# Extra matmuls between the expert slots of the main loop, aimed at unused columns of the output accumulator

A Trainium2 kernel in raw Bass, reviewed for correctness before it was run.

## The reference

~~~python
import jax, jax.numpy as jnp
from jax import lax
import numpy as np
D_MODEL = 1024
BATCH = 1
SEQ = 256
DEPTH = 2
N_EVEN = (DEPTH + 1) // 2
N_ODD = DEPTH // 2
ROPE_THETA = 10000.0
NORM_EPS = 1e-6
MLA_HEADS = 8
MLA_Q_LORA = 384
MLA_KV_LORA = 256
MLA_NOPE = 64
MLA_ROPE = 32
MLA_V = 64
ATTN_Q_BLOCK = 128
MOBA_HEADS = 8
MOBA_HEAD_DIM = 64
MOBA_BLOCK = 256
MOBA_TOPK = 3
MOBA_Q_CHUNK = 32
MOBA_QKV = 3 * MOBA_HEADS * MOBA_HEAD_DIM
SPLIT_POINTS = (MLA_Q_LORA, MLA_Q_LORA + MLA_KV_LORA, MLA_Q_LORA + MLA_KV_LORA + MLA_ROPE)
D_IN_PROJ = MLA_Q_LORA + MLA_KV_LORA + MLA_ROPE + MOBA_QKV
D_MIX = MLA_HEADS * MLA_V + MOBA_HEADS * MOBA_HEAD_DIM
CONV_WIDTH = 31
PEER_HEADS = 8
PEER_N_KEYS = 128
PEER_N_EXPERTS = PEER_N_KEYS * PEER_N_KEYS
PEER_D_KEY = 256
PEER_D_HALF = PEER_D_KEY // 2
PEER_TOPK = 16
PEER_TOKEN_CHUNK = 128
kernel_name = "hybrid_mla_moba_conformer_peer"
def rms_norm(x, g):
    xf = x.astype(jnp.float32)
    y = xf * lax.rsqrt(jnp.mean(xf * xf, axis=-1, keepdims=True) + NORM_EPS)
    return (y * g.astype(jnp.float32)).astype(x.dtype)
def layer_norm(x, g, b):
    xf = x.astype(jnp.float32)
    mu = jnp.mean(xf, axis=-1, keepdims=True)
    var = jnp.mean(jnp.square(xf - mu), axis=-1, keepdims=True)
    y = (xf - mu) * lax.rsqrt(var + NORM_EPS)
    return (y * g.astype(jnp.float32) + b.astype(jnp.float32)).astype(x.dtype)
def rope_angles(positions, dim):
    inv = 1.0 / (ROPE_THETA ** (jnp.arange(0, dim, 2, dtype=jnp.float32) / dim))
    ang = positions.astype(jnp.float32)[..., None] * inv
    return jnp.cos(ang), jnp.sin(ang)
def apply_rope(x, cos, sin):
    d2 = x.shape[-1] // 2
    x1, x2 = x[..., :d2], x[..., d2:]
    c = cos[:, :, None, :].astype(x.dtype)
    s = sin[:, :, None, :].astype(x.dtype)
    return jnp.concatenate([x1 * c - x2 * s, x2 * c + x1 * s], axis=-1)
def causal_attention_swept(q, k, v, scale):
    B, S, H, dk = q.shape
    nq = S // ATTN_Q_BLOCK
    qb = q.reshape(B, nq, ATTN_Q_BLOCK, H, dk).transpose(1, 0, 2, 3, 4)
    kpos = jnp.arange(S)
    def one_block(args):
        i, qi = args
        s = jnp.einsum('bqhd,bkhd->bhqk', qi, k, preferred_element_type=jnp.float32) * scale
        qpos = i * ATTN_Q_BLOCK + jnp.arange(ATTN_Q_BLOCK)
        s = jnp.where(kpos[None, :] <= qpos[:, None], s, -jnp.inf)
        p = jax.nn.softmax(s, axis=-1).astype(v.dtype)
        return jnp.einsum('bhqk,bkhd->bqhd', p, v)
    o = lax.map(one_block, (jnp.arange(nq), qb))
    return o.transpose(1, 0, 2, 3, 4).reshape(B, S, H, v.shape[-1])
def moba_attention(q, k, v):
    B, S, H, d = q.shape
    nb = -(-S // MOBA_BLOCK)
    pad = nb * MOBA_BLOCK - S
    kp = jnp.pad(k, ((0, 0), (0, pad), (0, 0), (0, 0)))
    vp = jnp.pad(v, ((0, 0), (0, pad), (0, 0), (0, 0)))
    k_blocks = kp.reshape(B, nb, MOBA_BLOCK, H, d).transpose(0, 3, 1, 2, 4)
    v_blocks = vp.reshape(B, nb, MOBA_BLOCK, H, d).transpose(0, 3, 1, 2, 4)
    counts = jnp.minimum(MOBA_BLOCK, S - jnp.arange(nb) * MOBA_BLOCK).astype(jnp.float32)
    k_mean = (k_blocks.astype(jnp.float32).sum(axis=3) / counts[None, None, :, None]).astype(k.dtype)
    topk = min(MOBA_TOPK, nb)
    scale = d ** -0.5
    nc = S // MOBA_Q_CHUNK
    qc = q.reshape(B, nc, MOBA_Q_CHUNK, H, d).transpose(1, 0, 2, 3, 4)
    bidx = jnp.arange(B)[:, None, None, None]
    hidx = jnp.arange(H)[None, :, None, None]
    blk_ids = jnp.arange(nb)
    def one_chunk(args):
        c, qi = args
        qpos = c * MOBA_Q_CHUNK + jnp.arange(MOBA_Q_CHUNK)
        own = (c * MOBA_Q_CHUNK) // MOBA_BLOCK
        gate = jnp.einsum('bqhd,bhnd->bhqn', qi, k_mean, preferred_element_type=jnp.float32)
        gate = jnp.where(blk_ids < own, gate, -jnp.inf)
        _, sel = lax.top_k(gate, topk)
        slot_ok = jnp.arange(topk) < own
        kg = k_blocks[bidx, hidx, sel]
        vg = v_blocks[bidx, hidx, sel]
        s_sel = jnp.einsum('bqhd,bhqjkd->bhqjk', qi, kg, preferred_element_type=jnp.float32) * scale
        s_sel = jnp.where(slot_ok[None, None, None, :, None], s_sel, -jnp.inf)
        ko = lax.dynamic_slice_in_dim(k_blocks, own, 1, axis=2)[:, :, 0]
        vo = lax.dynamic_slice_in_dim(v_blocks, own, 1, axis=2)[:, :, 0]
        s_own = jnp.einsum('bqhd,bhkd->bhqk', qi, ko, preferred_element_type=jnp.float32) * scale
        kpos_own = own * MOBA_BLOCK + jnp.arange(MOBA_BLOCK)
        s_own = jnp.where(kpos_own[None, :] <= qpos[:, None], s_own, -jnp.inf)
        s_all = jnp.concatenate([s_sel.reshape(B, H, MOBA_Q_CHUNK, topk * MOBA_BLOCK), s_own], axis=-1)
        p = jax.nn.softmax(s_all, axis=-1).astype(v.dtype)
        p_sel = p[..., :topk * MOBA_BLOCK].reshape(B, H, MOBA_Q_CHUNK, topk, MOBA_BLOCK)
        p_own = p[..., topk * MOBA_BLOCK:]
        return (jnp.einsum('bhqjk,bhqjkd->bqhd', p_sel, vg)
                + jnp.einsum('bhqk,bhkd->bqhd', p_own, vo))
    o = lax.map(one_chunk, (jnp.arange(nc), qc))
    return o.transpose(1, 0, 2, 3, 4).reshape(B, S, H, d)
def hybrid_attention(hn, w_in, q_norm, w_uq, kv_norm, w_ukv, w_out, cos_r, sin_r, cos_m, sin_m):
    B, S, _ = hn.shape
    proj = hn @ w_in
    c_q, c_kv, k_rope, moba_qkv = jnp.split(proj, SPLIT_POINTS, axis=-1)
    q = (rms_norm(c_q, q_norm) @ w_uq).reshape(B, S, MLA_HEADS, MLA_NOPE + MLA_ROPE)
    q_nope, q_pe = q[..., :MLA_NOPE], q[..., MLA_NOPE:]
    q_pe = apply_rope(q_pe, cos_r, sin_r)
    kv = (rms_norm(c_kv, kv_norm) @ w_ukv).reshape(B, S, MLA_HEADS, MLA_NOPE + MLA_V)
    k_nope, v_mla = kv[..., :MLA_NOPE], kv[..., MLA_NOPE:]
    k_pe = apply_rope(k_rope[:, :, None, :], cos_r, sin_r)
    q_full = jnp.concatenate([q_nope, q_pe], axis=-1)
    k_full = jnp.concatenate([k_nope, jnp.broadcast_to(k_pe, (B, S, MLA_HEADS, MLA_ROPE))], axis=-1)
    o_mla = causal_attention_swept(q_full, k_full, v_mla, (MLA_NOPE + MLA_ROPE) ** -0.5)
    mq, mk, mv = jnp.split(moba_qkv, 3, axis=-1)
    mq = apply_rope(mq.reshape(B, S, MOBA_HEADS, MOBA_HEAD_DIM), cos_m, sin_m)
    mk = apply_rope(mk.reshape(B, S, MOBA_HEADS, MOBA_HEAD_DIM), cos_m, sin_m)
    mv = mv.reshape(B, S, MOBA_HEADS, MOBA_HEAD_DIM)
    o_moba = moba_attention(mq, mk, mv)
    o = jnp.concatenate([o_mla.reshape(B, S, MLA_HEADS * MLA_V),
                         o_moba.reshape(B, S, MOBA_HEADS * MOBA_HEAD_DIM)], axis=-1)
    return o @ w_out
def conformer_conv(hn, w_in, b_in, w_dw, b_dw, ln_g, ln_b, w_out, b_out):
    a = hn @ w_in + b_in
    u, gate = jnp.split(a, 2, axis=-1)
    u = u * jax.nn.sigmoid(gate)
    u = lax.conv_general_dilated(u, w_dw[:, None, :], window_strides=(1,),
                                 padding=((CONV_WIDTH - 1, 0),),
                                 dimension_numbers=('NWC', 'WIO', 'NWC'),
                                 feature_group_count=D_MODEL) + b_dw
    u = jax.nn.silu(layer_norm(u, ln_g, ln_b))
    return u @ w_out + b_out
def peer_ffn(hn, w_q, subkeys, u_tab, v_tab):
    B, S, D = hn.shape
    T = B * S
    xt = hn.reshape(T // PEER_TOKEN_CHUNK, PEER_TOKEN_CHUNK, D)
    def one_chunk(xc):
        q = (xc @ w_q).reshape(PEER_TOKEN_CHUNK, PEER_HEADS, 2, PEER_D_HALF)
        s = jnp.einsum('thcd,hcnd->thcn', q, subkeys, preferred_element_type=jnp.float32)
        s_top, i_top = lax.top_k(s, PEER_TOPK)
        cand = s_top[:, :, 0, :, None] + s_top[:, :, 1, None, :]
        cand_idx = i_top[:, :, 0, :, None] * PEER_N_KEYS + i_top[:, :, 1, None, :]
        best, pos = lax.top_k(cand.reshape(PEER_TOKEN_CHUNK, PEER_HEADS, PEER_TOPK * PEER_TOPK), PEER_TOPK)
        idx = jnp.take_along_axis(cand_idx.reshape(PEER_TOKEN_CHUNK, PEER_HEADS, PEER_TOPK * PEER_TOPK), pos, axis=-1)
        g = jax.nn.softmax(best, axis=-1)
        u = u_tab[idx]
        act = jax.nn.gelu(jnp.einsum('td,thkd->thk', xc, u), approximate=False)
        v = v_tab[idx]
        return jnp.einsum('thk,thkd->td', (g * act).astype(v_tab.dtype), v)
    return lax.map(one_chunk, xt).reshape(B, S, D)
def setup_inputs(seed: int = 0) -> dict:
    key = jax.random.key(seed)
    ks = jax.random.split(key, 24)
    f32 = jnp.float32
    def nrm(k, shape, scale):
        return jax.random.normal(k, shape, f32) * scale
    def gain(k, shape):
        return 1.0 + 0.02 * jax.random.normal(k, shape, f32)
    x = jax.random.normal(ks[0], (BATCH, SEQ, D_MODEL), f32)
    offset = jax.random.randint(ks[1], (BATCH, 1), 0, 4096, dtype=jnp.int32)
    positions = offset + jnp.arange(SEQ, dtype=jnp.int32)[None, :]
    return {
        "x": x,
        "positions": positions,
        "norm_mix": gain(ks[2], (DEPTH, D_MODEL)),
        "norm_ffn": gain(ks[3], (DEPTH, D_MODEL)),
        "norm_final": gain(ks[4], (D_MODEL,)),
        "attn_w_in": nrm(ks[5], (N_EVEN, D_MODEL, D_IN_PROJ), D_MODEL ** -0.5),
        "mla_q_norm": gain(ks[6], (N_EVEN, MLA_Q_LORA)),
        "mla_w_uq": nrm(ks[7], (N_EVEN, MLA_Q_LORA, MLA_HEADS * (MLA_NOPE + MLA_ROPE)), MLA_Q_LORA ** -0.5),
        "mla_kv_norm": gain(ks[8], (N_EVEN, MLA_KV_LORA)),
        "mla_w_ukv": nrm(ks[9], (N_EVEN, MLA_KV_LORA, MLA_HEADS * (MLA_NOPE + MLA_V)), MLA_KV_LORA ** -0.5),
        "attn_w_out": nrm(ks[10], (N_EVEN, D_MIX, D_MODEL), 0.5 * D_MIX ** -0.5),
        "conv_w_in": nrm(ks[11], (N_ODD, D_MODEL, 2 * D_MODEL), D_MODEL ** -0.5),
        "conv_b_in": nrm(ks[12], (N_ODD, 2 * D_MODEL), 0.01),
        "conv_w_dw": nrm(ks[13], (N_ODD, CONV_WIDTH, D_MODEL), CONV_WIDTH ** -0.5),
        "conv_b_dw": nrm(ks[14], (N_ODD, D_MODEL), 0.01),
        "conv_ln_g": gain(ks[15], (N_ODD, D_MODEL)),
        "conv_ln_b": nrm(ks[16], (N_ODD, D_MODEL), 0.01),
        "conv_w_out": nrm(ks[17], (N_ODD, D_MODEL, D_MODEL), 0.5 * D_MODEL ** -0.5),
        "conv_b_out": nrm(ks[18], (N_ODD, D_MODEL), 0.01),
        "peer_w_q": nrm(ks[19], (DEPTH, D_MODEL, PEER_HEADS * PEER_D_KEY), D_MODEL ** -0.5),
        "peer_subkeys": nrm(ks[20], (DEPTH, PEER_HEADS, 2, PEER_N_KEYS, PEER_D_HALF), PEER_D_HALF ** -0.5),
        "peer_u": nrm(ks[21], (DEPTH, PEER_N_EXPERTS, D_MODEL), D_MODEL ** -0.5),
        "peer_v": nrm(ks[22], (DEPTH, PEER_N_EXPERTS, D_MODEL), 0.5 * PEER_HEADS ** -0.5),
    }
def reference(x, positions, norm_mix, norm_ffn, norm_final, attn_w_in, mla_q_norm, mla_w_uq,
              mla_kv_norm, mla_w_ukv, attn_w_out, conv_w_in, conv_b_in, conv_w_dw, conv_b_dw,
              conv_ln_g, conv_ln_b, conv_w_out, conv_b_out, peer_w_q, peer_subkeys, peer_u, peer_v):
    cos_r, sin_r = rope_angles(positions, MLA_ROPE)
    cos_m, sin_m = rope_angles(positions, MOBA_HEAD_DIM)
    h = x
    for layer in range(DEPTH):
        hn = rms_norm(h, norm_mix[layer])
        i = layer // 2
        if layer % 2 == 0:
            mix = hybrid_attention(hn, attn_w_in[i], mla_q_norm[i], mla_w_uq[i], mla_kv_norm[i],
                                   mla_w_ukv[i], attn_w_out[i], cos_r, sin_r, cos_m, sin_m)
        else:
            mix = conformer_conv(hn, conv_w_in[i], conv_b_in[i], conv_w_dw[i], conv_b_dw[i],
                                 conv_ln_g[i], conv_ln_b[i], conv_w_out[i], conv_b_out[i])
        h = h + mix
        h = h + peer_ffn(rms_norm(h, norm_ffn[layer]), peer_w_q[layer], peer_subkeys[layer],
                         peer_u[layer], peer_v[layer])
    return rms_norm(h, norm_final)
_drawn_inputs = setup_inputs
def setup_inputs(seed=0):
    import zlib
    import numpy as np
    out = dict(_drawn_inputs(seed))
    spreads = {}
    factors = {'norm_mix': 4.478,
     'norm_ffn': 12.89,
     'norm_final': 8.263,
     'mla_q_norm': 8.0,
     'mla_kv_norm': 8.0,
     'conv_b_in': 35.354,
     'conv_b_dw': 25.738,
     'conv_ln_g': 27.892,
     'conv_ln_b': 54.053,
     'conv_b_out': 20.115}
    for name, (base, spread) in spreads.items():
        noise = np.random.default_rng([zlib.crc32(name.encode()), seed]).standard_normal(out[name].shape)
        drawn = base * np.exp(spread * noise) if base else spread * noise
        out[name] = __import__('jax').numpy.asarray(drawn.astype(out[name].dtype))
    for name, factor in factors.items():
        out[name] = (out[name] * factor).astype(out[name].dtype)
    return out
~~~

## The kernel before

This version passed the check below.

Parts that the change does not touch are left out, as marked.

~~~python
from contextlib import ExitStack
import numpy as np
import concourse.bass as bass
from concourse import mybir
P = 128
SEQ, D = 256, 1024
TILES = SEQ // P
KD = D // P
LAYERS = 2
EPS = 1e-6
THETA = 10000.0
HEADS = 8
Q_LORA, KV_LORA, NOPE, ROPE, VD = 384, 256, 64, 32, 64
QK = NOPE + ROPE
HD = 64
MOBA = HEADS * HD
OFF_KV, OFF_ROPE = Q_LORA, Q_LORA + KV_LORA
OFF_MQ = OFF_ROPE + ROPE
OFF_MK, OFF_MV = OFF_MQ + MOBA, OFF_MQ + 2 * MOBA
D_IN = OFF_MQ + 3 * MOBA
NQ = HEADS * QK
TAPS = 31
KEYS, TOPK, HALF = 128, 16, 128
EXPERTS = KEYS * KEYS
NF = ROPE // 2 + HD // 2
PHASES = LAYERS * TILES
CHUNK = 512
PROJ_CHUNKS = [(n, min(CHUNK, D_IN - n)) for n in range(0, D_IN, CHUNK)]
ATTN_HEADS = 2 * HEADS
QT = 32
QUAD = P // QT
GROUPS = P // QT
PER_GROUP = HEADS // QUAD
ROUNDS = GROUPS * PER_GROUP
GROUP_SLOTS = PER_GROUP * TOPK
SLOTS = GROUPS * GROUP_SLOTS
ALL_SLOTS = PHASES * SLOTS
RING = 7
WTS = 4
DQ = D // QUAD
C_MIX = 0
C_BIN = C_MIX + LAYERS * KD
C_BDW = C_BIN + 2 * KD
C_LNG = C_BDW + KD
C_LNB = C_LNG + KD
C_QN = C_LNB + KD
C_KVN = C_QN + Q_LORA // P
C_TAPS = C_KVN + KV_LORA // P
COLS = C_TAPS + KD * TAPS
K_ID, K_IOTA = 0, P
K_INV = K_IOTA + TOPK
K_ID32 = K_INV + NF
KCOLS = K_ID32 + QT
N_PROJ, N_NORM = 5, 4
N_ROW = 2
J_C, J_U, J_KV, J_MQT, J_HEAD = 0, 2, 4, 6, 12
J_QT, J_KT = (6, 8), (8, 10)
J_OT = J_HEAD + 3 * ATTN_HEADS
PAIRS = ATTN_HEADS // 2
J_OT2 = J_HEAD + 3 * PAIRS
J_W = J_OT2 + 2
N_MIX = J_W + 2
J_GLU, J_ACC, J_Z, J_CW = 2, 2 + KD, 4 + KD, 6 + KD
N_CONV = J_CW + 2
SECOND = 3000
FIRST_PARTS, WARM_UP, BUSY_SLOTS = 4, 14, 10
PROJ_AT = [0, SECOND]
OUT_AT = SECOND + 7
N_MOBA = 2
MIX_AT = [N_PROJ, N_PROJ + J_OT - N_MOBA + N_NORM - N_ROW + 4]
HEAD_AT = [MIX_AT[0] + J_HEAD - N_MOBA, MIX_AT[1] + J_HEAD]
MOBA_AT = [SECOND + 4, MIX_AT[1] + J_MQT]
NORM_AT = [MIX_AT[0] + J_OT - N_MOBA - N_ROW, MIX_AT[1] + N_MIX]
PROJ_JOB = [[2, 3, 4, SECOND + 2, SECOND + 3],
            [NORM_AT[0] + N_NORM + 3, NORM_AT[0] + N_NORM + 1, NORM_AT[0] + N_NORM, NORM_AT[0] + N_NORM + 2, SECOND + 6]]
WIN_AT = [3, 1, 0, 2]
CONV_AT = [NORM_AT[1] + N_NORM, NORM_AT[1] + 2 * N_NORM + N_CONV]
NORM_AT += [CONV_AT[0] + N_CONV, CONV_AT[1] + N_CONV]
NORM_AT.append(NORM_AT[PHASES - 1] + N_NORM)
BANKS = 3
PEER = 6000
Q_BANK, T_BANK, S_BANK = PEER, PEER + 1000, PEER + 2000
Q_TURN0, T_TURN0, S_TURN0 = 5, 5, 5
EARLY_Q, EARLY_T, EARLY_S = Q_BANK + Q_TURN0, T_BANK + T_TURN0, S_BANK + S_TURN0
TAPS_JOB = [EARLY_Q + 2 + t + (t + 2) * HEADS for t in range(TILES)]
FIRST_REP = 6
# ... lines 87 to 104 left out
HEAD_ORDER = [(4, 5, 6, 7, 0, 1, 2, 3), (2, 5, 3, 1, 4, 7, 6, 0), (0, 1, 2, 3, 4, 5, 6, 7), (7, 5, 0, 1, 2, 3, 4, 6)]
AGAIN = (HEADS + 4, HEADS + 5)
STREAM, LAST_PHASE = 2 * HEADS, (PHASES - 1) * HEADS
KEPT = HEADS - 2
# ... lines 109 to 120 left out
HEAD_W = KD * 2 * HALF + 2 * KEYS
HEAD_K = KD * 2 * HALF
SPARE_KV, SPARE_PROJ = HEAD_W - 2 * D, HEAD_W - OFF_MV
CIN_PLACE = (3, 2, 0, 1)
OUT_HEADS = [2, 4, 6, 8, 10, 12, 14]
PAIR_HEADS = [(0, 1), (2, 3), (4, 5), (6, 7), (8, 10), (9, 11), (12, 14), (13, 15)]
PAIR_SLOT = [32 + 6 * q for q in range(PAIRS)]
GLU_ORDER = [0, 1, 2, 6, 7, 5, 3, 4]
GLU_SLOT = [6 + 4 * i for i in range(KD)]
TAPS_FROM, TAPS_TO = 21, 78
DVE_TAPS = [(c, k) for some in ((0, 1, 2), (3, 4)) for k in range(TAPS) for c in some]
PE_TAPS = [(c, k) for c in (6, 7, 5) for k in range(TAPS)]
PE_TAPS_FROM, PE_TAPS_TO = 29, 75
DIAGS = 4
REP_SLOTS = {1: 24, 2: 40, 3: 70}
NORM_SLOT = [94, 95, 95]
FINAL_SLOT, FINAL_ROWS_SLOT = 92, 108
# ... lines 138 to 143 left out
REST_SLOT = [3, 6, 9, 12, 15, 19, 25, 29]
# ... lines 145 to 152 left out
def build(nc, x_in, pos_in, cols_in, const_in, mask_in, w_in, w_uq, w_ukv, w_out, c_in, c_out, c_bout,
          heads_in, gains_in, table, out):
    f32, bf16, i32, u32 = mybir.dt.float32, mybir.dt.bfloat16, mybir.dt.int32, mybir.dt.uint32
    ALU, ACT, AX = mybir.AluOpType, mybir.ActivationFunctionType, mybir.AxisListType
    ctx = ExitStack()
    with ctx:
        def sb(name, words, dt=f32):
            return ctx.enter_context(nc.sbuf_tensor(name, [P, words], dt))
        def sem(name):
            return ctx.enter_context(nc.semaphore(name))
# ... lines 163 to 208 left out
        MK, VA = HEADS * P, HEADS * P + MOBA
# ... lines 210 to 229 left out
        uT = part["uT"].rearrange("p (c t) -> p c t", c=KD)
        acc = part["acc"].rearrange("p (c t) -> p c t", c=KD)
        cbias = part["acc"]
        v = part["v"]
        sig = [v[:, i * P:(i + 1) * P] for i in range(2)]
        diag = [v[:, (2 + i) * P:(3 + i) * P] for i in range(DIAGS)]
        qq = sb("qq", 4 * P)
        q_t, q_T = qq[:, 0:2 * P], qq[:, 2 * P:4 * P]
        eq = sb("eq", 4 * P)
        cand = eq[:, 0:2 * KEYS]
        junk = eq[:, :].bitcast(bf16)
        top = sb("top", 2 * TOPK)
        topi = sb("topi", 2 * TOPK, u32)
        topf = sb("topf", 2 * TOPK)
        best = sb("best", TOPK)
        pos = sb("pos", TOPK, u32)
        pos2 = sb("pos2", 2 * TOPK, u32)
        sel = sb("sel", 2 * TOPK)
        idx = [sb(f"idx{i}", TOPK, u32) for i in range(2)]
        nbest = sb("nbest", 1)
        e_g = sb("e_g", TOPK)
        e_sum = sb("e_sum", 1)
        e_inv = sb("e_inv", 1)
        gident = sb("gident", TOPK * QT)
        dot = sb("dot", TOPK)
        gel = sb("gel", TOPK)
        wts = sb("wts", WTS * QT)
        inv = wts[:, 0:NF]
        small = sb("small", 16)
        ends = sb("ends", 2, u32)
        posi, posf = sel[:, 0:TILES].bitcast(i32), sel[:, TILES:2 * TILES]
        rnorm = sb("rnorm", TILES)
        warm = sb("warm", 1)
        ones = sb("ones", P)
        hidden, turned = gident[:, 2 * P:3 * P], [gident[:, 3 * P:4 * P], wts[:, :]]
        rows, rinv = part["sums"][:, 0:ATTN_HEADS], part["sums"][:, ATTN_HEADS:2 * ATTN_HEADS]
        nmax = small[:, 14:16]
        uq_room, ukv_room = part["uq"], part["ukv"]
        proj_room = [part[f"proj{t}"][:, 0:HEAD_W] for t in range(TILES)]
        tile_room = arena[:, at_tiles:at_tiles + HEAD_W]
        at_acc = conv_size["cin"] + conv_size["cout"] + conv_size["uT"]
        acc_room = arena[:, at_acc:at_acc + HEAD_W]
        again_room = [arena[:, conv_size["cin"] + i * HEAD_W:conv_size["cin"] + (i + 1) * HEAD_W] for i in range(2)]
        early_room = [head2, head, proj_room[1], proj_room[0]]
        early_scores = gident[:, 2 * KEYS:4 * KEYS]
        half_w, split_keys = [part["pp"], part["qT"]], o[:, D - 2 * KEYS:D]
        first_room = [None, proj_room[0], head, tile_room, head2, uq_room, ukv_room, proj_room[1]]
        next_room = [ukv_room, proj_room[0], proj_room[1], uq_room, again_room[0], again_room[1], head, head2]
        stream = [acc_room, head, head2]
        last_room = [head, head2] + [kept[:, i * HEAD_W:(i + 1) * HEAD_W] for i in range(KEPT)]
        first_parts = [3, 1, 1, 2, 0, 1, 1, 1]
        quad_room = [early_room, first_room[0:QUAD]]
        def weights_in(room, k):
            if room is None:
                return half_w[k // (KD // 2)][:, k % (KD // 2) * 2 * HALF:(k % (KD // 2) + 1) * 2 * HALF]
            return room[:, k * 2 * HALF:(k + 1) * 2 * HALF]
        def keys_in_room(room, c):
            if room is None:
                return split_keys[:, c * KEYS:(c + 1) * KEYS]
            return room[:, HEAD_K + c * KEYS:HEAD_K + (c + 1) * KEYS]
        def room_of(H):
            p, h = divmod(H, HEADS)
            if p == 0:
                return first_room[h]
            if p == 1:
                return next_room[h]
            return stream[stream_room(H)] if streamed(H) else last_room[h]
        quarter_gain, same_row, last_rows = xns[:, 0:DQ], rep[:, 0:P], hT[:, 0:DQ]
        squares, square_sum = hT[:, DQ:2 * DQ], hT[:, 2 * DQ:2 * DQ + 1]
        ypsum = ctx.enter_context(nc.psum_tensor("ypsum", [P, D], f32))
        qpsum = ctx.enter_context(nc.psum_tensor("qpsum", [P, CHUNK], f32))
        tpsum = ctx.enter_context(nc.psum_tensor("tpsum", [P, CHUNK], f32))
        spsum = ctx.enter_context(nc.psum_tensor("spsum", [P, CHUNK], f32))
        banks = [ctx.enter_context(nc.psum_tensor(f"bank{b}", [P, CHUNK], f32)) for b in range(BANKS)]
        banks += [qpsum, tpsum, spsum]
        def y_of(G, j):
            return ypsum[j * QT:(j + 1) * QT, G % 2 * CHUNK:G % 2 * CHUNK + DQ]
        ident_in, cols_loaded, consts_in = sem("ident_in"), sem("cols_loaded"), sem("consts_in")
        early_in = sem("early_in")
        first_in = [sem(f"first_in{H}") for H in range(HEADS)]
        x_loaded = [sem(f"x_loaded{t}") for t in range(TILES)]
        win_in = [sem(f"win_in{n}") for n in range(len(PROJ_CHUNKS))]
        win_part_in = [sem(f"win_part_in{i}") for i in range(FIRST_PARTS - 1)]
        uq_in, ukv_in, wout_in = sem("uq_in"), sem("ukv_in"), sem("wout_in")
        again_in = [sem(f"again_in{i}") for i in range(2)]
        stream_in = [sem(f"stream_in{i}") for i in range(3)]
        kept_in = sem("kept_in")
        gain_in = sem("gain_in")
        cin_in = [sem(f"cin_in{j}") for j in range(4)]
        cout_a_in, cout_b_in, cbias_in = sem("cout_a_in"), sem("cout_b_in"), sem("cbias_in")
        out_sent = sem("out_sent")
        bank_full = [sem(f"bank_full{b}") for b in range(2 * BANKS)]
        bank_free = [sem(f"bank_free{b}") for b in range(2 * BANKS)]
        dve_step, act_step = sem("dve_step"), sem("act_step")
        rnorm_ready, hn_ready, xn_ready, ones_ready = sem("rnorm_ready"), sem("hn_ready"), sem("xn_ready"), sem("ones_ready")
        cn_ready, rope_ready, qpe_ready = sem("cn_ready"), sem("rope_ready"), sem("qpe_ready")
        max_ready, weights_ready, out_ready = sem("max_ready"), sem("weights_ready"), sem("out_ready")
        o_ready, x_mixed = sem("o_ready"), sem("x_mixed")
        half_mixed, half_squared = sem("half_mixed"), sem("half_squared")
        tap_ready, tap_used = sem("tap_ready"), sem("tap_used")
        sig_ready, acc_ready, z_ready = sem("sig_ready"), sem("acc_ready"), sem("z_ready")
        cout_taken = sem("cout_taken")
        routed, ends_ready, last_u_in = sem("routed"), sem("ends_ready"), sem("last_u_in")
        best_ready, exp_ready, gates_ready = sem("best_ready"), sem("exp_ready"), sem("gates_ready")
        dot_ready, wts_ready = sem("dot_ready"), sem("wts_ready")
        ring_free, settled = sem("ring_free"), sem("settled")
        row_in = [sem(f"row_in{b}") for b in range(RING)]
        same_ready, squares_ready, sums_ready, last_ready = sem("same_ready"), sem("squares_ready"), sem("sums_ready"), sem("last_ready")
        y_taken, final_ready, id_ready = sem("y_taken"), sem("final_ready"), sem("id_ready")
        def full(eng, j):
            eng.wait_ge(bank_full[bank_no(j)], turn_no(j) + 1)
        def emptied(eng, j):
            eng.wait_ge(bank_free[bank_no(j)], turn_no(j) + 1)
        def bank_of(eng, j):
            if turn_no(j):
                eng.wait_ge(bank_free[bank_no(j)], turn_no(j))
            return banks[bank_no(j)]
        def held(eng, signal, count):
            if count > 0:
                eng.wait_ge(signal, count)
        def settle(eng):
            eng.sem_inc(settled, 1)
        class Own:
            def __init__(self, eng, signal):
                self.eng, self.sem, self.n = eng, signal, 0
            def did(self, ins):
                ins.then_inc(self.sem, 1)
                self.n += 1
            def wait(self, back=0):
                self.eng.wait_ge(self.sem, self.n - back)
            def then(self, ins):
                self.did(ins)
                self.wait()
        def out_half(t, i):
            return (t + i) % 2
        block = ctx.enter_context(nc.Block())
        @block.sync
        def _(sp):
            sp.dma_start(xt(0), x_in[0:P, :]).then_inc(x_loaded[0], 16)
            sp.dma_start(cols[:, :], cols_in[:, :]).then_inc(cols_loaded, 16)
            for c, (n, w) in enumerate(PROJ_CHUNKS):
                room = win_[c].rearrange("p k n -> p (k n)")
                parts = FIRST_PARTS if c == 0 else 1
                for i in range(parts):
                    m = w * KD // parts
                    sp.dma_start(room[:, i * m:(i + 1) * m], w_in[:, n * KD + i * m:n * KD + (i + 1) * m])\
                      .then_inc(win_part_in[i - 1] if i else win_in[c], 16)
                if c == 1:
                    sp.dma_start(xt(1), x_in[P:SEQ, :]).then_inc(x_loaded[1], 16)
            sp.dma_start(part["uq"], w_uq[:, :]).then_inc(uq_in, 16)
            sp.dma_start(part["ukv"][:, 0:2 * D], w_ukv[:, :]).then_inc(ukv_in, 16)
# ... lines 381 to 438 left out
            load_first(7)
            for p in range(PHASES):
                if p == 2:
                    full(sp, CONV_AT[1] + J_GLU + KD - 1)
# ... lines 443 to 477 left out
            for j in range(2):
                sp.dma_start(out[last:SEQ, j * DQ:(j + 1) * DQ], last_rows[j * QT:(j + 1) * QT, :]).then_inc(out_sent, 16)
            sp.wait_ge(out_sent, 6 * 16)
        @block.gpsimd
# ... lines 482 to 506 left out
        def _(pe):
            def mm(o_, l, r, start, stop, **kw):
                return nc.tensor.matmul(o_, l, r, start=start, stop=stop, **kw)
            def transposes(j, srcs, rows_=P):
# ... lines 511 to 517 left out
            def gemm(j, lhs, rhs, width, half=None):
                bank = banks[bank_no(j)] if half == 1 else bank_of(pe, j)
                n = len(lhs)
                for k in range(n // 2 if half == 1 else 0, n // 2 if half == 0 else n):
                    last = mm(bank[:, 0:width], lhs[k], rhs[k], k == 0, k == n - 1)
                if half != 0:
                    last.then_inc(bank_full[bank_no(j)], 1)
# ... lines 525 to 528 left out
            def project(t, c, ks=range(KD)):
# ... lines 530 to 534 left out
                for k in ks:
# ... lines 536 to 538 left out
                    if t == 0 and c == 0 and k and k % m == 0:
                        pe.wait_ge(win_part_in[k // m - 1], 16)
                    last = mm(bank[:, 0:w], hTs[t][:, k, :], win_[c][:, k, :], k == 0, k == KD - 1)
                if ks[-1] == KD - 1:
                    last.then_inc(bank_full[bank_no(j)], 1)
# ... lines 544 to 547 left out
            def add_output(k, half):
                if half == 0:
                    emptied(pe, OUT_AT + k)
                if k == 0 and half == 0:
                    pe.wait_ge(wout_in, 16)
                last = mm(ypsum[:, half * CHUNK:(half + 1) * CHUNK], hT_[:, k, :], wout[:, k, half * CHUNK:(half + 1) * CHUNK],
                          k == 0, k == KD - 1)
                if k == KD - 1:
# ... lines 556 to 565 left out
            def latents(t):
                J = MIX_AT[t]
# ... lines 568 to 598 left out
            def scores(t, a):
# ... lines 600 to 606 left out
                bank = bank_of(pe, j)
                mm(bank[:, 0:P], queries_of(a), keys_of(a, t), True, True).then_inc(bank_full[bank_no(j)], 1)
            def turn_weights(t, a):
                j = HEAD_AT[t] + 3 * a
# ... lines 611 to 618 left out
            def scores2(q):
# ... lines 620 to 624 left out
                for i, a in enumerate(PAIR_HEADS[q]):
                    mm(bank[:, i * SEQ:(i + 1) * SEQ], ident16[:, :], mask16[:, :], True, False)
                    last = mm(bank[:, i * SEQ:(i + 1) * SEQ], queries_of(a), keys_of(a, slice(0, TILES)), False, True)
                last.then_inc(bank_full[bank_no(j)], 1)
            def turn_weights2(q):
# ... lines 630 to 632 left out
            def weigh_values2(q):
# ... lines 634 to 636 left out
                for i, a in enumerate(PAIR_HEADS[q]):
                    for s in range(TILES):
                        val = vmla[s][:, a * VD:(a + 1) * VD] if a < HEADS else \
                            proj[s][:, OFF_MV + (a - HEADS) * HD:OFF_MV + (a - HEADS + 1) * HD]
                        last = mm(bank[:, i * VD:(i + 1) * VD], pT2[:, (i * TILES + s) * P:(i * TILES + s + 1) * P], val,
                                  s == 0, s == TILES - 1)
                last.then_inc(bank_full[bank_no(j + 2)], 1)
# ... lines 644 to 653 left out
            def glu(t, i, g):
# ... lines 655 to 662 left out
                for k in range(KD):
                    last = mm(bank[:, g * P:(g + 1) * P], cin[:, CIN_PLACE[c // 2], k, cs:cs + P], hT_[:, k, :], k == 0, k == KD - 1)
                if g == 1:
                    last.then_inc(bank_full[bank_no(j)], 1)
            def tap(t, i):
# ... lines 668 to 673 left out
                pe.wait_ge(tap_ready, t * len(PE_TAPS) + i + 1)
                last = mm(bank[:, i // TAPS * P:(i // TAPS + 1) * P], diag[i % DIAGS], uT[:, c, k + t * P:k + (t + 1) * P],
                          k == 0, k == TAPS - 1)
                last.then_inc(tap_used if i < len(PE_TAPS) - 1 else bank_full[bank_no(TAPS_JOB[t])], 1)
            def conv_out(t, i, half):
# ... lines 679 to 684 left out
                for k in range(half * KD // 2, (half + 1) * KD // 2):
                    last = mm(bank[:, :], hT_[:, k, :], cout[:, k, :], k == 0, False)
                if half == 0:
                    last.then_inc(cout_taken, 1)
                else:
                    pe.wait_ge(cbias_in, 16 * (t + 1))
                    mm(bank[:, :], ones[0:1, :], cbias[0:1, n:n + CHUNK], False, True).then_inc(bank_full[bank_no(j)], 1)
            def beside_attention(s):
                if s == 0:
# ... lines 694 to 745 left out
            def gains(p):
                pe.wait_ge(gain_in, 16 * (p + 1))
                for half in range(2):
                    j = NORM_AT[p] + half
                    bank = bank_of(pe, j)
                    mm(bank[:, :], ones[0:1, :], xn[0:1, half * CHUNK:(half + 1) * CHUNK], True, True).then_inc(bank_full[bank_no(j)], 1)
            def turn_input(p):
                for half in range(2):
# ... lines 754 to 758 left out
            def replicate(G, halves=range(2)):
                for half in halves:
                    j = rep_jobs(G)[half]
                    bank = bank_of(pe, j)
                    g = G % GROUPS
                    mm(bank[:, :], rep[:, g * P:(g + 1) * P], xn[:, half * CHUNK:(half + 1) * CHUNK], True, True)\
                        .then_inc(bank_full[bank_no(j)], 1)
            def early_queries(e):
                bank = bank_of(pe, EARLY_Q + e)
                for k in range(KD):
                    if k % 4 == 0:
                        emptied(pe, NORM_AT[0] + N_ROW + k // 4)
                    for i in range(QUAD):
                        last = mm(bank[i * QT:(i + 1) * QT, 0:2 * HALF], xnT[:, k, 0:QT], weights_in(quad_room[e][i], k),
                                  k == 0, k == KD - 1, skip_group_check=True)
                last.then_inc(bank_full[bank_no(EARLY_Q + e)], 1)
            def early_turn(e):
                emptied(pe, EARLY_Q + e)
                transposes(EARLY_T + 2 * e, [q_t[:, c * HALF:(c + 1) * HALF] for c in range(2)])
            def early_scores_of(e):
                emptied(pe, EARLY_T + 2 * e)
                bank = bank_of(pe, EARLY_S + 2 * e)
                for c in range(2):
                    for i in range(QUAD):
                        last = mm(bank[i * QT:(i + 1) * QT, c * KEYS:(c + 1) * KEYS], q_T[:, c * P + i * QT:c * P + (i + 1) * QT],
                                  keys_in_room(quad_room[e][i], c), True, True, skip_group_check=True)
                last.then_inc(bank_full[bank_no(EARLY_S + 2 * e)], 1)
            def head_queries(H, half):
# ... lines 787 to 801 left out
                for k in range(half * KD // 2, (half + 1) * KD // 2):
                    w = weights_in(room_of(H), k)
                    last = mm(bank[:, 0:2 * HALF], xnT[:, k, :], w, k == 0, k == KD - 1)
                if half:
                    last.then_inc(bank_full[bank_no(q_job(H))], 1)
# ... lines 807 to 809 left out
            def head_scores(H):
# ... lines 811 to 813 left out
                for c in range(2):
                    k_c = keys_in_room(room_of(H), c)
                    last = mm(bank[:, c * KEYS:(c + 1) * KEYS], q_T[:, c * P:(c + 1) * P], k_c, True, True)
                last.then_inc(bank_full[bank_no(s_job(H))], 1)
            def seed(G):
                g, t = G % GROUPS, G // GROUPS % TILES
                held(pe, y_taken, G - 1)
                for j in range(QUAD):
                    mm(y_of(G, j), ident[:, g * QT:(g + 1) * QT], xt(t)[:, j * DQ:(j + 1) * DQ], True, False, skip_group_check=True)
            def add_slot(n):
                G, b = n // GROUP_SLOTS, n % RING
                pe.wait_ge(wts_ready, n + 1)
                if n == ALL_SLOTS - 1:
                    pe.wait_ge(row_in[b], 16 * (n // RING + 1))
                w = wts[:, n % WTS * QT:(n % WTS + 1) * QT]
                for j in range(QUAD):
                    last = mm(y_of(G, j), w, row(b)[:, D + j * DQ:D + (j + 1) * DQ], False, n % GROUP_SLOTS == GROUP_SLOTS - 1,
                              skip_group_check=True)
                last.then_inc(ring_free, 1)
            def heads_at(H, a):
                p, h = divmod(H, HEADS)
                if a == 4:
                    head_scores(H)
                if a == 2:
                    if p and h == 2:
                        replicate(p * GROUPS, (1,))
                    head_turn(H)
                if a == 0:
                    if p and h == 2:
                        replicate(p * GROUPS, (0,))
                    head_queries(H, 0)
                if a == 1:
                    head_queries(H, 1)
            def beside_heads(p, s):
                if s == NORM_SLOT[p - 1] - 1:
                    gains(p)
                if s == NORM_SLOT[p - 1] + 1:
                    turn_input(p)
                for h in range(HEADS):
                    heads_at(p * HEADS + h, s - head_slot(p, h))
            pe.wait_ge(ones_ready, 1)
            for i in range(WARM_UP):
                mm(ypsum[:, 0:P], ones[:, :], ones[:, :], True, True)
            pe.wait_ge(ident_in, 16)
            turn_rows(0)
            project(0, 0)
            project(0, 1)
            turn_rows(1)
            project(0, 2)
            project(0, 3)
            pe.wait_ge(consts_in, 5 * 16)
            latents(0)
            project(0, 4)
            for i in range(2):
                queries(0, i)
            for i in range(2):
                keys_values(0, i)
            turn_queries(0)
            turn_keys(0)
            turn_moba(0)
            pe.wait_ge(id_ready, 1)
            scores(0, 0)
            for a in range(ATTN_HEADS):
                turn_weights(0, a)
                if a + 1 < ATTN_HEADS:
                    scores(0, a + 1)
                fill(a)
                weigh_values(0, a)
            turn_output(KD - 1)
            add_output(KD - 2, 1)
            for half in range(2):
                add_output(KD - 1, half)
            project(1, 2, range(5))
            turn_input(0)
            pe.wait_ge(early_in, 16 * QUAD)
            early_queries(0)
            early_turn(0)
            early_scores_of(0)
            project(1, 2, range(5, KD))
            replicate(0)
            project(1, 1)
            project(1, 3)
            project(1, 0)
            for n in range(ALL_SLOTS):
                p, s = divmod(n, SLOTS)
                if n % GROUP_SLOTS == 0:
                    seed(n // GROUP_SLOTS)
                add_slot(n)
                if p:
                    beside_heads(p, s + SLOTS)
                if p == 0:
                    beside_attention(s)
                if p in (1, 2):
                    beside_conv(p - 1, s)
                for g, at_ in REP_SLOTS.items():
                    if s == at_:
                        replicate(p * GROUPS + g)
                if p + 1 < PHASES:
                    beside_heads(p + 1, s)
                elif s == FINAL_SLOT - 2:
                    gains(PHASES)
                if ALL_SLOTS - BUSY_SLOTS <= n < ALL_SLOTS - 1:
                    for i in range(4):
                        mm(qpsum[:, 0:P], ones[:, :], ones[:, :], True, True)
            pe.wait_ge(same_ready, 1)
            pe.wait_ge(squares_ready, 1)
            mm(tpsum[:, 0:1], same_row, square_sum, True, True).then_inc(sums_ready, 1)
        @block.scalar
        def _(act):
            own = Own(act, act_step)
            def run(out_, in_, func=ACT.Copy, **kw):
                return nc.scalar.activation(out_, in_, func, **kw)
            def free(j, ins):
                ins.then_inc(bank_free[bank_no(j)], 1)
            def take(j, out_, n=CHUNK, rows_=P, **kw):
                full(act, j)
                free(j, run(out_, banks[bank_no(j)][0:rows_, 0:n], **kw))
            def take_scaled(j, dst, k0, count, col):
                full(act, j)
                for i in range(count):
                    last = run(dst[:, k0 + i, :], banks[bank_no(j)][:, i * P:(i + 1) * P], scale=cols[:, col + i:col + i + 1])
                free(j, last)
            def turn_rows(t):
                for i in range(2):
                    take_scaled(PROJ_AT[t] + i, hTs[t], 4 * i, 4, C_MIX + 4 * i)
            def project(t, c):
                n, w = PROJ_CHUNKS[c]
                act.wait_ge(rnorm_ready, t + 1)
                take(PROJ_JOB[t][c], proj[t][:, n:n + w], w, scale=rnorm[:, t:t + 1])
            def output_block(k):
                take(OUT_AT + k, hT_[:, k, :], P)
            def latents(t):
                J = MIX_AT[t]
                if t:
                    act.wait_ge(x_mixed, t)
                take_scaled(J + J_C, cTs[t], 0, 3, C_QN)
                take_scaled(J + J_C + 1, cTs[t], 3, 2, C_KVN)
            def queries(t, i):
                w = (CHUNK, NQ - CHUNK)[i]
                take(MIX_AT[t] + J_U + i, qsb[:, i * CHUNK:i * CHUNK + w], w)
            def keys_values(t, i):
                j = MIX_AT[t] + J_KV + i
                if i == 0:
                    full(act, j)
                    free(j, run(kfull[:, :, 0:NOPE], banks[bank_no(j)][:, :].rearrange("p (h d) -> p h d", h=HEADS)))
                else:
                    take(j, vmla[t])
            def turn_queries(t):
                for i in range(2):
                    take(MIX_AT[t] + J_QT[t] + i, qT[0:QK, 4 * i:4 * i + 4, :].rearrange("p h t -> p (h t)"), rows_=QK, scale=QK ** -0.5)
            def turn_keys(t):
                for i in range(2):
                    take(MIX_AT[t] + J_KT[t] + i, tiles_[0:QK, t, 4 * i * P:4 * (i + 1) * P], rows_=QK)
            def first_use(func):
                own.then(run(warm[:, :], ident[:, 0:1], func))
            def turn_moba(t):
                take(MOBA_AT[t], mqT[:, :, :].rearrange("p h t -> p (h t)"), scale=HD ** -0.5)
                take(MOBA_AT[t] + 1, tiles_[:, t, MK:MK + MOBA])
            def exponentials(t, a):
                j, W = HEAD_AT[t] + 3 * a, (t + 1) * P
                act.wait_ge(max_ready, t * ATTN_HEADS + a + 1)
                if a >= 2:
                    emptied(act, j - 5)
                run(pb[a % 2][:, 0:W], turned[a % 2], ACT.Exp, scale=-1.0,
# ... lines 978 to 1052 left out
            def beside_conv(t, s):
                J = CONV_AT[t]
# ... lines 1055 to 1105 left out
            def take_group(G):
                g, t = G % GROUPS, G // GROUPS % TILES
                act.wait_ge(ring_free, RING + min((G + 1) * GROUP_SLOTS + 1, ALL_SLOTS))
                for j in range(QUAD):
                    last = run(xt(t)[g * QT:(g + 1) * QT, j * DQ:(j + 1) * DQ], y_of(G, j))
                last.then_inc(y_taken, 1)
            def heads_at(H, a):
# ... lines 1113 to 1171 left out
            for n in range(ALL_SLOTS):
                p, s = divmod(n, SLOTS)
                R, k = divmod(n, TOPK)
                weigh_slot(n)
                if k == 8 and R + 1 < PHASES * ROUNDS:
                    peer_exp(R + 1)
                if n % GROUP_SLOTS == 1 and n > GROUP_SLOTS:
# ... lines 1179 to 1185 left out
                for g, at_ in REP_SLOTS.items():
                    if s == at_ + 2:
                        replicate(p * GROUPS + g)
                if p + 1 < PHASES:
                    beside_heads(p + 1, s)
            act.wait_ge(ring_free, RING + ALL_SLOTS)
            run(squares, ypsum[:, CHUNK:CHUNK + DQ], ACT.Square, accum_out=square_sum).then_inc(squares_ready, 1)
            act.wait_ge(last_ready, 1)
            for j in range(2, QUAD):
                act.dma_start(out[SEQ - QT:SEQ, j * DQ:(j + 1) * DQ], last_rows[j * QT:(j + 1) * QT, :]).then_inc(out_sent, 16)
        @block.vector
        def _(dve):
            own = Own(dve, dve_step)
            V = nc.vector
            def free(j, ins):
                ins.then_inc(bank_free[bank_no(j)], 1)
            BIG = float(2 ** 26)
# ... lines 1203 to 1283 left out
            def maximum2(q):
                j = HEAD_AT[1] + 3 * q
                full(dve, j)
                V.tensor_reduce(nmax, banks[bank_no(j)][:, :].rearrange("p (h t) -> p h t", h=2), AX.X, ALU.max, negate=True)\
                 .then_inc(max_ready, 1)
            def turn_weights2(q):
# ... lines 1290 to 1339 left out
            def conv_norm(t):
                J = CONV_AT[t]
# ... lines 1342 to 1421 left out
            def last_ends():
                a, b = sel[:, TOPK - 1:TOPK], sel[:, 2 * TOPK - 1:2 * TOPK]
                dve.wait_ge(routed, PHASES * ROUNDS)
                for i in range(2):
                    if i:
# ... lines 1427 to 1456 left out
            def first_start():
                lo, hi = slice(0, CHUNK), slice(CHUNK, D)
                dve.wait_ge(out_ready, 1)
                V.tensor_tensor(xt(0)[:, lo], xt(0)[:, lo], ypsum[:, lo], ALU.add).then_inc(half_mixed, 1)
                dve.wait_ge(out_ready, 2)
                V.tensor_tensor(xt(0)[:, hi], xt(0)[:, hi], ypsum[:, hi], ALU.add).then_inc(x_mixed, 1)
                dve.wait_ge(x_mixed, 1)
                own.then(V.tensor_tensor_reduce(out=junk[:, lo], in0=xt(0)[:, hi], in1=xt(0)[:, hi], scale=BIG / D, scalar=EPS * BIG,
# ... lines 1465 to 1480 left out
            ROUTE_AT = {4: (0,), 5: (1,), 6: (2,), 7: (3,), 8: (4, 5)}
# ... lines 1482 to 1517 left out
            def final(t, rows_):
                dve.wait_ge(y_taken, PHASES * GROUPS - (TILES - 1 - t) * GROUPS - (P - rows_) // QT)
                xs = xt(t)[0:rows_, :]
                own.then(V.tensor_tensor_reduce(out=part["uT"][0:rows_, 0:D], in0=xs, in1=xs, scale=BIG / D, scalar=EPS * BIG,
                                                op0=ALU.mult, op1=ALU.add, accum_out=small[0:rows_, 0:1]))
                power(small[:, 0:1], 1, small[:, 2:3], small[:, 4:5])
                for half in range(2):
                    j, at_ = NORM_AT[PHASES] + half, slice(half * CHUNK, (half + 1) * CHUNK)
                    full(dve, j)
                    V.scalar_tensor_tensor(out=xs[:, at_], in0=xs[:, at_], scalar=small[0:rows_, 2:3], in1=banks[bank_no(j)][0:rows_, :],
                                           op0=ALU.mult, op1=ALU.mult).then_inc(final_ready, 1)
            def spread_weights():
                for j in range(QUAD):
                    bank = banks[bank_no(NORM_AT[PHASES] + j // 2)]
                    own.did(V.tensor_copy(quarter_gain[j * QT:(j + 1) * QT, :], bank[j * QT:(j + 1) * QT, j % 2 * DQ:(j % 2 + 1) * DQ]))
                dve.wait_ge(y_taken, PHASES * GROUPS - 1)
                V.tensor_copy(same_row.rearrange("p (s t) -> p s t", s=QUAD), ident32[:, :].unsqueeze(1).to_broadcast([P, QUAD, QT]))\
                 .then_inc(same_ready, 1)
            def last_group():
                dve.wait_ge(sums_ready, 1)
                own.then(V.tensor_scalar(small[:, 0:1], tpsum[:, 0:1], BIG / D, EPS * BIG, ALU.mult, ALU.add))
                power(small[:, 0:1], 1, small[:, 2:3], small[:, 4:5])
                V.scalar_tensor_tensor(out=last_rows, in0=ypsum[:, CHUNK:CHUNK + DQ], scalar=small[:, 2:3], in1=quarter_gain,
                                       op0=ALU.mult, op1=ALU.mult).then_inc(last_ready, 1)
            V.memset(ones[:, :], 1.0).then_inc(ones_ready, 1)
            project(0)
            dve.wait_ge(ident_in, 16)
# ... lines 1545 to 1591 left out
            for n in range(ALL_SLOTS):
                p, s = divmod(n, SLOTS)
                R, k = divmod(n, TOPK)
                dots(n)
                if R + 1 < PHASES * ROUNDS:
                    for part_ in ROUTE_AT.get(k, ()):
                        route(R + 1, part_)
                        if part_ == 5 and R + 2 == PHASES * ROUNDS:
                            last_ends()
                    if k == 10:
# ... lines 1602 to 1606 left out
                if p in (1, 2):
                    beside_conv(p - 1, s)
                if p + 1 < PHASES and s == NORM_SLOT[p]:
                    peer_start(p + 1)
                if p == PHASES - 1 and s == FINAL_SLOT:
                    final(0, P)
                if p == PHASES - 1 and s == FINAL_ROWS_SLOT:
                    final(1, P - QT)
                if p == PHASES - 1 and s == FINAL_ROWS_SLOT + 2:
                    spread_weights()
            last_group()
def kernel(**inputs):
# ... lines 1619 to 1630 left out
    const = np.concatenate([np.eye(P, dtype=f), np.tile(np.arange(TOPK, dtype=f), (P, 1)), np.tile(inv.astype(f), (P, 1)),
                            np.tile(np.eye(QT, dtype=f), (QUAD, 1))], axis=1)
# ... lines 1633 to 1651 left out
    args = [nc.dram_tensor(f"{k}_dram", v.shape, mybir.dt.from_np(v.dtype), kind="ExternalInput").ap() for k, v in arrays.items()]
    out = nc.dram_tensor("out_dram", (SEQ, D), mybir.dt.float32, kind="ExternalOutput").ap()
# ... lines 1654 to 1657 left out
~~~

## The change

Between expert slots the TensorE waits for weights and rows, and long gaps let its clock fall back to half rate. The change issues two small matmuls of `ones` after every `add_slot` in the first three phases to keep the array busy. Their results are never read. They go to `idle_out`, columns 256 to 383 of `ypsum`, which `y_of` never addresses, so no further PSUM tensor is needed.

~~~diff
--- before.py
+++ after.py
@@ -301,8 +301,9 @@
         tpsum = ctx.enter_context(nc.psum_tensor("tpsum", [P, CHUNK], f32))
         spsum = ctx.enter_context(nc.psum_tensor("spsum", [P, CHUNK], f32))
         banks = [ctx.enter_context(nc.psum_tensor(f"bank{b}", [P, CHUNK], f32)) for b in range(BANKS)]
         banks += [qpsum, tpsum, spsum]
+        idle_out = ypsum[:, DQ:DQ + P]
         def y_of(G, j):
             return ypsum[j * QT:(j + 1) * QT, G % 2 * CHUNK:G % 2 * CHUNK + DQ]
         ident_in, cols_loaded, consts_in = sem("ident_in"), sem("cols_loaded"), sem("consts_in")
         early_in = sem("early_in")
@@ -898,8 +899,11 @@
                 p, s = divmod(n, SLOTS)
                 if n % GROUP_SLOTS == 0:
                     seed(n // GROUP_SLOTS)
                 add_slot(n)
+                if p < PHASES - 1:
+                    for i in range(2):
+                        mm(idle_out, ones[:, :], ones[:, :], True, True, skip_group_check=True)
                 if p:
                     beside_heads(p, s + SLOTS)
                 if p == 0:
                     beside_attention(s)
~~~

## The check

The check is the build for the chip, then a run in the instruction-level simulator with its race detector on. The run must end, and the outputs must be finite and agree with the reference within bounds. The ways it can end:

A. it passes
B. a data race: two accesses to the same memory (SBUF, PSUM or DRAM) that nothing orders, a PSUM bank conflict among them
C. a semaphore race: a wait that different increments can meet, or an increment or clear that is not ordered with a wait and can change what the wait sees
D. deadlock or hang: instructions wait on each other for ever, whether the build finds the cycle, the simulator stops, or the run times out
E. NaN or inf turns up in an output or on the way
F. wrong values: finite, but they differ from the reference by more than the check allows
G. a read of memory that was never written or still holds another tile's data, or an access out of bounds
H. the build refuses the kernel: no space, an operand or instruction that the hardware rules do not allow, or a check of the builder such as low-precision accumulation
I. the chip stops the program with an error

## The review, before the run

**Geometry.** `DQ` is 256 and `CHUNK` is 512. `ypsum` is [128, 1024] fp32, which is two 2 KiB banks. `y_of(G, j)` is quadrant j, columns 0–255 for even G (first bank) and 512–767 for odd G (second bank). `idle_out = ypsum[:, DQ:DQ + P]` is columns 256–383 over all four quadrants. No column is shared with `y_of`, but the bank is the one that every even group uses. With the other six tensors, all eight banks are allocated.

**PE write against ACT read, least trusted.** `GROUP_SLOTS` is 32 and `SLOTS` is 128.
- `take_group(G)` waits for `RING + min((G + 1) * GROUP_SLOTS + 1, ALL_SLOTS)`. For G=0 that is `add_slot(32)`, the first slot of group 1. ACT then makes four reads of the first bank.
- Before the change PE was in the second bank by then, and `held(pe, y_taken, G - 1)` kept the next even group's seed away until the read was done.
- Now the two idle matmuls after slot 32, and those after later slots of group 1, write the first bank. They wait on nothing and signal nothing. `ring_free` was incremented before them, and on PE `y_taken` is consulted only in `seed`.
- ACT reads `y_of(0, j)` at its n = 33, just after `weigh_slot(33)`, while PE runs slot 33 and its idle pair. The reads take roughly 1.4 µs in all, so overlap in time is likely as well as unordered.
- The same holds for G = 0, 2, 4, 6, 8 and 10, since groups 1 to 11 lie in phases 0 to 2. The Trainium skill's PSUM page counts a TensorE write and a ScalarE read in one bank and quadrant as a collision even at disjoint columns.

**Written bits, a second fault.** The idle matmul has `start=True`. The PSUM page says such a matmul clears the bits of the whole bank over the quadrants written, not only its own columns.
- In an even group, `seed` opens the accumulation and `add_slot` continues with start False. The idle pair after `add_slot(0)` clears the bits of columns 0–255 in all quadrants, so `add_slot(1)` overwrites seed plus slot 0.
- Each later slot overwrites the one before it. Only slot 31 survives, without the residual from `xt(t)`.
- That happens in 6 of the 12 groups of phases 0 to 2, half the token rows, so the finite result would be far off.
- `skip_group_check=True` silences a group check and does not change the clear. Odd groups keep their bits.

**Which shows first.** Wrong values are seen when the outputs are compared after the run. A bank conflict is reported during the run, around slot 33. If the detector looked only at bytes, the outcome would be wrong values.

**Checked and safe.**
- `ones` is fp32, is written once in the code shown, and is ordered by `pe.wait_ge(ones_ready, 1)`.
- Shapes are legal: 128 by 128 into 128 columns inside one bank. The warm-up already issues the same operands into `ypsum[:, 0:P]`.
- No semaphore count changes, as the idle matmuls carry no `then_inc`. No new wait exists, so there is no deadlock.
- Attention's use of `ypsum` ends before the loop: `first_start` reads both halves and increments `x_mixed` before the seeds depend on it.
- Phase 3 has no idle matmuls in `ypsum`. `squares` and `last_group` read columns 512–767 only, and the old busy matmuls stay in `qpsum`.
- Clearing bits leaves data readable, as `head_scores` already relies on with two starts in one bank. No unwritten read or NaN follows.
- The two idle writes to the same columns are on one in-order engine.

Chances: A 5, B 55, C 1, D 1, E 1, F 34, G 1, H 1, I 1.

Forecast: B.

## The result

The version failed with a data race.

~~~text
PsumBankConflict: PSUM bank conflict (core 0): Activation READ(ypsum) and the earlier PE WRITE(ypsum) both use PSUM bank 0, partitions 0-31, and nothing orders them: the earlier instruction is PE instruction #656 and engine Activation is only synchronized with PE instructions through #654. Two engines may not access one 2048-byte PSUM bank within the same 32-partition quadrant at the same time, reads included and whether or not their bytes overlap (here partitions 0-127 on PE and 0-31 on Activation): the bank is one single-ported RAM per partition and the hardware does not arbitrate. On trn2 the NEFF runs to completion and NRT reports TRAINIUM_NC_ERROR_TYPE_PSUM_COLLISION (NRT_EXEC_COMPLETED_WITH_ERR, code 1004), a colliding read can return corrupted data and a colliding Activation or DVE write is mostly dropped; measured for every pairing of a PE write, an Activation read or write and a DVE read or write in one block, clean across quadrants and across banks. Order the two with a semaphore wait, or put them on different banks. (neuron-cc's scheduler fences such pairs, in a pass concourse does not run; Tile serializes the accesses to each PSUM bank.)
Prior Instruction I-3705 :  PE Matmult out=[dt.float32@ypsum_set+256:[[1024, 128], [1, 128]]] in=[dt.float32@ones_set:[[128, 128], [1, 128]], dt.float32@ones_set:[[128, 128], [1, 128]]] start_tensor_calc=True stop_tensor_calc=True tile_size=(128, 128) tile_position=(0, 0) 
Current Instruction I-8862 : ACT Activation wait:S[ring_free]>=40 out=[dt.float32@x_set:[[2048, 32], [1, 256]]] in=[dt.float32@ypsum_set:[[1024, 32], [1, 256]], 0, 1, 0] func=ActivationFunctionType.Copy 
  Fi
~~~

## The repair

A later version passed the same check. Against the failing version:

~~~diff
--- before.py
+++ after.py
@@ -296,19 +296,19 @@
             return stream[stream_room(H)] if streamed(H) else last_room[h]
         quarter_gain, same_row, last_rows = xns[:, 0:DQ], rep[:, 0:P], hT[:, 0:DQ]
         squares, square_sum = hT[:, DQ:2 * DQ], hT[:, 2 * DQ:2 * DQ + 1]
         ypsum = ctx.enter_context(nc.psum_tensor("ypsum", [P, D], f32))
         qpsum = ctx.enter_context(nc.psum_tensor("qpsum", [P, CHUNK], f32))
         tpsum = ctx.enter_context(nc.psum_tensor("tpsum", [P, CHUNK], f32))
         spsum = ctx.enter_context(nc.psum_tensor("spsum", [P, CHUNK], f32))
         banks = [ctx.enter_context(nc.psum_tensor(f"bank{b}", [P, CHUNK], f32)) for b in range(BANKS)]
         banks += [qpsum, tpsum, spsum]
-        idle_out = ypsum[:, DQ:DQ + P]
+        idle_out = [ypsum[:, g * CHUNK + DQ:g * CHUNK + DQ + P] for g in range(2)]
         def y_of(G, j):
             return ypsum[j * QT:(j + 1) * QT, G % 2 * CHUNK:G % 2 * CHUNK + DQ]
         ident_in, cols_loaded, consts_in = sem("ident_in"), sem("cols_loaded"), sem("consts_in")
         early_in = sem("early_in")
         first_in = [sem(f"first_in{H}") for H in range(HEADS)]
         x_loaded = [sem(f"x_loaded{t}") for t in range(TILES)]
         win_in = [sem(f"win_in{n}") for n in range(len(PROJ_CHUNKS))]
         win_part_in = [sem(f"win_part_in{i}") for i in range(FIRST_PARTS - 1)]
         uq_in, ukv_in, wout_in = sem("uq_in"), sem("ukv_in"), sem("wout_in")
@@ -896,19 +896,19 @@
             project(1, 3)
             project(1, 0)
             for n in range(ALL_SLOTS):
                 p, s = divmod(n, SLOTS)
                 if n % GROUP_SLOTS == 0:
                     seed(n // GROUP_SLOTS)
                 add_slot(n)
                 if p < PHASES - 1:
                     for i in range(2):
-                        mm(idle_out, ones[:, :], ones[:, :], True, True, skip_group_check=True)
+                        mm(idle_out[n // GROUP_SLOTS % 2], ones[:, :], ones[:, :], False, False, skip_group_check=True)
                 if p:
                     beside_heads(p, s + SLOTS)
                 if p == 0:
                     beside_attention(s)
                 if p in (1, 2):
                     beside_conv(p - 1, s)
                 for g, at_ in REP_SLOTS.items():
                     if s == at_:
                         replicate(p * GROUPS + g)
~~~

## Which parts matter

Each of these was run through the same check:

- only the part of the repair at lines 905 to 905 (from `mm(idle_out, ones[:, :], ones[:, :], True, True, skip_group_check=True`) of the failing version: was refused by the build ("AssertionError: matmul output free dimension mismatch: expected 128 (rhs free dimension), but got 1 /   line 1658, in kernel: build(nc, *args, out) /   line 507, in build: @block.tensor")

## Why

The fault is the target and the placement of one line: `mm(idle_out, ones[:, :], ones[:, :], True, True, skip_group_check=True)`, with `idle_out = ypsum[:, DQ:DQ + P]`. `DQ` is 256, so the output is columns 256–383 on all 128 partitions. These columns lie in the first 512-column bank of `ypsum`, the bank that `y_of` gives to every even group.

Trace group 0. `add_slot(0)` to `add_slot(31)` accumulate into the first bank. ACT then reads the sums in `take_group(0)`, which waits for `RING + min((G + 1) * GROUP_SLOTS + 1, ALL_SLOTS)`, that is 7 + 33 = 40. This is the `S[ring_free]>=40` in the message. The operands agree: `ypsum` from column 0, 256 columns, partitions 0–31 is `y_of(0, 0)`.

The wait orders ACT behind PE up to the last matmul of `add_slot(32)`. The next two PE instructions in code order are the idle pair of trip 32. They carry no `then_inc`, so the wait on 40 says nothing about them. The message has PE ordered through #654 and the conflicting write at #656, which fits the second of that pair.

Before the change this wait was enough. From slot 32 on, PE accumulated in the second bank, and `held(pe, y_taken, G - 1)` kept `seed(2)` out of the first bank until ACT was done. The idle writes never look at `y_taken`. At least the idle pair of trip 32 can meet the read; a later pair also follows its own slot's wait on `wts_ready`, and the code that signals it is left out. The same pattern recurs for the reads of groups 2, 4, 6, 8 and 10.

The repair makes `idle_out` a list with one range per bank and picks `idle_out[n // GROUP_SLOTS % 2]`, the bank of the group being accumulated. The idle writes then inherit the existing ordering on both sides:
- **Entry:** they follow `seed(G)`, which from G = 2 on waits for `y_taken` of G − 1, so `take_group(G - 2)` has left that bank.
- **Exit:** the pair after a group's last slot precedes the first `add_slot` of group G + 1 on PE. The `+ 1` in ACT's wait covers exactly that slot.

This is a cure. During `take_group(G)` PE writes only the other bank of `ypsum`.

The same line also turns `True, True` into `False, False`. This orders nothing and does not remove the reported conflict. It matters for the values, because the idle output now shares the bank of the group being accumulated, in odd groups as well as even ones. The Trainium skill's "PSUM — Partial Sum Buffer" page says a starting matmul clears the written bits of the whole bank over the quadrants it writes. The next `add_slot` would then overwrite the partial sum. With start False the bits of columns 0–255 stay set. The idle columns merely accumulate: 64 products of 128 per group, at most 8192, because each group's seeds clear their bits again.

The failing version already had this second defect in its even groups, from slot 0 on. The simulator stopped at the conflict, so no output was compared.

The run with line 905 alone was refused by the build: indexing the single slice no longer yields a 128-column output. It shows that the line needs the new list. It does not separate the bank choice from the flags. A version with the new banks and the old `True, True` was not run, nor was one with the old bank and `False, False`.

## On a chip

Yes. The PSUM skill page and the tool message both say that a TensorE write and a ScalarE read in one bank and quadrant at the same time end the run with error 1004 and can return wrong data to the reader, even at disjoint columns. By the same page the start flag would also make each later slot of an even group overwrite its partial sum, without any error.

## The review in hindsight

The forecast was right, and the reported conflict is the one the review placed first. The deciding step was refusing to stop at "No column is shared with `y_of`" and going on to "but the bank is the one that every even group uses". It then computed the release point, "For G=0 that is `add_slot(32)`", and noted that the idle pair comes after that increment and consults `y_taken` nowhere. The message confirms this number: a wait for 40, which is 7 + 33.

The review also named the cleared written bits as a second fault and weighed which would show first. It argued that a conflict is reported during the run, while values are compared only afterwards. The run ended that way. The repair changes the start flag as well, which agrees with that second finding, though no run isolates it. No step of the review is contradicted by the result.

## What to carry to other kernels

When filler or warm-up matmuls are added, treat their output as owning the whole PSUM bank in every quadrant they write, not just their columns. List every other engine that reads or writes that bank, and find the wait that covers the filler; a semaphore incremented by an earlier matmul does not cover one issued after it. If the filler must share a bank with an open accumulation, check that its columns are disjoint from the sums, that it falls between that group's existing waits, and that it carries no start flag, since by the PSUM skill page a start clears the written bits of the whole bank over those quadrants.
